# A change to a kernel

A Trainium2 kernel in raw Bass. Each change is traced through the code before it is run; then its result is given, and at the end why.

## The inputs

From the reference program:

~~~python
D_MODEL = 1024
BATCH = 1
SEQ = 256
DEPTH = 2
GRID_W = 64
CTX_LEN = 256
QBLK = 128
ROPE_THETA = 10000.0
EPS = 1e-6
NEG = -1e30
DH = 64
N_BRANCH = 4
BR_WIDTH = 8 * DH
H_A = 8
Q_LORA = 256
KV_LORA = 128
NOPE_A = 64
ROPE_A = 32
V_A = 64
H_B = 8
KV_B = 2
WINDOW = 128
H_C = 8
KH_MAX = 8
KW = 16
H_D = 8
KV_D = 2
D_FF = 256 * (-(-8 * D_MODEL // (3 * 256)))
MOD_CHUNKS = 6
IN_SPLITS = (
    ('a_cq', Q_LORA), ('a_ckv', KV_LORA), ('a_kr', ROPE_A),
    ('b_q', H_B * DH), ('b_k', KV_B * DH), ('b_v', KV_B * DH),
    ('c_q', H_C * DH), ('c_k', H_C * DH), ('c_v', H_C * DH),
    ('d_q', H_D * DH), ('d_k', KV_D * DH), ('d_v', KV_D * DH),
    ('gate', N_BRANCH * D_MODEL),
)
IN_COLS = sum(w for _, w in IN_SPLITS)
kernel_name = 'hybrid_gated_mixer_dit'
_drawn_inputs = setup_inputs
def setup_inputs(seed: int = 0) -> dict:
    key = jax.random.key(seed)
    ks = jax.random.split(key, 23)
    f32 = jnp.float32
    def nrm(k, shape, std):
        return jax.random.normal(k, shape, f32) * std
    def gain(k, n):
        return 1.0 + 0.05 * jax.random.normal(k, (DEPTH, n), f32)
    L = DEPTH
    return {
        'x': nrm(ks[0], (BATCH, SEQ, D_MODEL), 1.0),
        'c': nrm(ks[1], (BATCH, D_MODEL), 1.0),
        'ctx': nrm(ks[2], (BATCH, CTX_LEN, D_MODEL), 1.0),
        'c_ctx': nrm(ks[3], (D_MODEL,), 1.0),
        'w_mod': nrm(ks[4], (L, D_MODEL, MOD_CHUNKS * D_MODEL), 0.5 * D_MODEL ** -0.5),
        'b_mod': nrm(ks[5], (L, MOD_CHUNKS * D_MODEL), 0.02),
        'g_pre_mix': gain(ks[6], D_MODEL),
        'g_post_mix': gain(ks[7], D_MODEL),
        'g_pre_ffn': gain(ks[8], D_MODEL),
        'g_post_ffn': gain(ks[9], D_MODEL),
        'w_in': nrm(ks[10], (L, D_MODEL, IN_COLS), D_MODEL ** -0.5),
        'g_a_q': gain(ks[11], Q_LORA),
        'g_a_kv': gain(ks[12], KV_LORA),
        'w_a_uq': nrm(ks[13], (L, Q_LORA, H_A * (NOPE_A + ROPE_A)), Q_LORA ** -0.5),
        'w_a_ukv': nrm(ks[14], (L, KV_LORA, H_A * (NOPE_A + V_A)), KV_LORA ** -0.5),
        'sink_b': nrm(ks[15], (L, H_B), 0.5),
        'rpb_c': nrm(ks[16], (L, H_C, 2 * KH_MAX - 1, 2 * KW - 1), 0.2),
        'g_d_q': gain(ks[17], DH),
        'g_d_k': gain(ks[18], DH),
        'w_branch': nrm(ks[19], (L, N_BRANCH, BR_WIDTH, D_MODEL), BR_WIDTH ** -0.5),
        'w_out': nrm(ks[20], (L, D_MODEL, D_MODEL), D_MODEL ** -0.5),
        'w_ffn_in': nrm(ks[21], (L, D_MODEL, 2 * D_FF), D_MODEL ** -0.5),
        'w_ffn_out': nrm(ks[22], (L, D_FF, D_MODEL), D_FF ** -0.5),
    }
def setup_inputs(seed=0):
    import zlib
    import numpy as np
    out = dict(_drawn_inputs(seed))
    spreads = {}
    factors = {'g_pre_mix': 3.043,
     'g_post_ffn': 2.845,
     'g_a_q': 8.0,
     'g_a_kv': 4.893,
     'sink_b': 64.0,
     'rpb_c': 6.678,
     'g_d_q': 8.0,
     'g_d_k': 8.0}
    for name, (base, spread) in spreads.items():
        noise = np.random.default_rng([zlib.crc32(name.encode()), seed]).standard_normal(out[name].shape)
        drawn = base * np.exp(spread * noise) if base else spread * noise
        out[name] = jnp.asarray(drawn.astype(out[name].dtype))
    for name, factor in factors.items():
        out[name] = (out[name] * factor).astype(out[name].dtype)
    return out
~~~

## The kernel

This version passes the check below. Parts that the changes do not touch are left out, as marked.

~~~python
from contextlib import ExitStack
import math
import numpy as np
import concourse.bass as bass
from concourse import mybir
ALU = mybir.AluOpType
ACT = mybir.ActivationFunctionType
F32 = mybir.dt.float32
F32R = mybir.dt.float32r
AX_X = mybir.AxisListType.X
P = 128
DEPTH, D, SEQ, CTX, DFF, DH = 2, 1024, 256, 256, 2816, 64
NTOK = SEQ + CTX
KT = D // P
# ... lines 15 to 18 left out
QL, KVL, NOPE, ROPE = 256, 128, 64, 32
DA = NOPE + ROPE
# ... lines 21 to 38 left out
SET_PLACES = {('A', 5): (0, 0, 0, 0, .34), ('A', 7): (0, 0, 0, 0, .34, .5, .5), ('B', 7): (0, .1, .2, .35, .35, .6, .7),
              ('B', 20): (-.3, -.3, -.3, -.3, -.3, 0, 0, 0, 0, 0, 0, .34, .34, .4, .4, .4, .67, .67, .67, .67),
# ... lines 41 to 54 left out
for _n, _w in (('ident', 128), ('ones', 1), ('power', 8), ('rotB', 128), ('cosB', 256), ('sinB', 256),
# ... lines 56 to 69 left out
FARENA = 4096
RINGS = {'acc': 3, 'raw': 3, 'rawk': 1, 'tmp': 2, 'fil': 2, 'gate0': 14, 'gate': 8, 'gate2': 8, 'Q': 2, 'K': 2, 'V': 2, 'S': 2, 'P': 2, 'Pn': 2, 'T': 1,
         'PT': 2, 'pv': 1, 'w': W_RING, 'load': L_RING, 'merge': 1, 'spare': 1, 'b3': 1, 'b4': 1, 'bias': 2, 'tab': 2, 'small': 2, 'mod': 2, 'mod1': 4, 'modf': 1}
SIGNALS = {
    'pe': {
        'cin': ('c_turned',), 'par': ('par_turned',), 'xin': ('xin_turned',), 'mod0': ('mod0_pe',), 'mod0sum': (),
# ... lines 76 to 82 stand in the diff
        'un0': ('x_normed',), 'ysq': ('ysq_done',), 'hsq': ('hsq_done',), 'rowput': (), 'rowget': (), 'apA': ('ap_full', 'ap_hi'),
        'evac': ('raw_ready',), 'evacsq': ('rawsq_ready',), 'qks': ('op_hi',), 'vs': ('v_hi',), 'vas': ('va_hi',), 'tab': (), 'bias': ('bias_hi',),
        'ex': ('exp_done',), 'exB': ('exp_done',), 'sinkex': ('sink_done',), 'trs': ('pt_hi',), 'ov': ('o_hi',), 'gsig': ('gate_tanh',),
        'ms': ('m_hi',), 'fsig': ('ffn_sig',), 'fh': ('hid_hi',)},
    'dve': {
        'cin': ('c_silu', 'c_done'), 'mod0': ('mod0_dve',), 'xevd': ('xin_right',), 'mod0add': ('mod0_shift', 'mod0_scale'),
# ... lines 89 to 100 stand in the diff
          'dve': {'stat': 'widen', 'modadd': 'modbias', 'rope': 'ropeadd', 'ropeA': 'ropeaddA', 'mxB': 'sinkmin', 'ov': 'ovadd'}}
LATER = {
    'act': {'qks': 1, 'ysq': -0.5, 'gsig': -1, 'ms': 3.5, 'evac': -0.5},
    'dve': {'un_b': 0.5, 'gmul': -1, 'ystat': -0.5, 'bias': -3.5, 'split': 0.5, 'qks': 0.5, 'ovadd': 0.5, 'ms': 3.5,
        'rope': -0.5, 'vs': 0.5},
    'pool': {'rope': -2, 'gacc': 3},
    'pe': {'bcast': 0.5, 'sc': 2, 'vtr': 0.5},
# ... lines 108 to 170 left out
class Plan:
    def __init__(self):
        self.steps, self.tile = [], {}
        self.slot, self.freed, self.users = {}, {}, {r: [] for r in RINGS}
# ... lines 175 to 179 left out
    def step(self, kind, key, **facts):
        self.steps.append((kind, key, facts))
        self.made.update((name, key) for engine in SIGNALS for name in raised(engine, kind))
# ... lines 183 to 185 left out
    def take(self, ring, key, *frees):
        users = self.users[ring]
        n = RINGS[ring]
        self.slot[ring, key] = len(users) % n
        self.freed[ring, key] = users[-n] if len(users) >= n else ()
        users.append(frees)
    def gemm(self, key, pieces, src, kt_of, rows, n, frees, need=(), ring='acc'):
        self.take(ring, key, *frees)
# ... lines 194 to 198 left out
    def columns(self, kind, key, f):
        if kind in ('mm', 'mm_a', 'mm_b'):
# ... lines 201 to 204 left out
        if kind in ('gmm', 'gmm_a', 'gmm_b'):
            at = f['side'] * SEQ
            return sum(3 * ((SEQ if f['both'] and kind != 'gmm' else n) - at + 32) for *_, n in self.tile[key[0]]['members'] if at < n)
        if kind in ('ym', 'ym_a', 'ym_b'):
            return 3 * (HALF + 32) * len(f['tts'])
        if kind in ('tr', 'bcast', 'xin', 'vtr'):
# ... lines 211 to 213 left out
        if kind in ('sc', 'va_a', 'va_b'):
            return 3 * 544
        if kind == 'sc2':
            u, _, side, _ = key
            return 3 * 544 + 900 + ((4 * 288 if u[1] == 'C' else 320) if side == 'x' and u[1] in 'BC' else 0)
        if kind == 'pv':
            return 2 * (4 if key[2] == 'x' else 2) * 288
        if kind == 'modsum':
# ... lines 222 to 228 stand in the diff
        begin, seconds, later = self.clock[self.settled], SECOND.get(engine, {}), LATER[engine]
        out = []
        for i, (kind, key, f) in enumerate(self.steps):
            if kind == 'split' and (engine, key in self.on_pool) in (('dve', True), ('pool', False)):
                continue
            for part in (kind, seconds.get(kind)):
# ... lines 235 to 245 left out
def win_pieces(l, name, c0, cols=P, halves=None):
    starts = [OFF[name] + h * DH for h in halves] if halves else [OFF[name] + c0]
    return [dict(w='w_in', l=l, row=4 * j, nk=4, cols=cols, starts=starts) for j in range(2)]
def build_plan():
    p = Plan()
    S = p.steps
    def norm_stat(nm, srcs, nh, dim, n, frees):
        p.take('acc', ('stat', nm), ('stat_mean', nm))
        p.step('stat', nm, srcs=srcs, nh=nh, dim=dim, n=n)
        p.take('acc', ('bc', nm), *frees)
        p.step('bcast', nm, n=n)
    def group(key, members, pieces, of):
        p.tile[key] = dict(pieces=pieces, members=members, of=of)
        for k, ring, frees, c0, cols, n in members:
            p.take(ring, k, *frees)
            p.tile[k] = dict(group=key, ring=ring, rows=cols, n=n)
    def normed(key, l, which, side, cols, bank=None):
        p.take('fil', ('ap', key), ('ap_lo', key))
# ... lines 264 to 294 left out
    def begin(nm, l, which, first, nts, hooks):
        both = nts > 2
# ... lines 297 to 311 left out
        def low(i):
# ... lines 313 to 324 left out
        for i, (kind, side, kt) in enumerate(parts):
# ... lines 326 to 365 left out
    for l in range(DEPTH):
# ... lines 367 to 375 left out
        if l == 0:
            for kt in range(KT + 1):
                if kt < KT and kt != 4:
                    normed((nm, 0, kt), 0, 0, None, NTOK)
                if kt:
                    p.step('apB', (nm, 0, kt - 1), side=None, cols=NTOK)
# ... lines 382 to 384 left out
                    if kt == 4:
                        first_columns(1)
                        normed((nm, 0, kt), 0, 0, None, NTOK)
# ... lines 388 to 391 left out
        def proj(name, key, n, c0=0, cols=P, halves=None, frees=(), need=None):
            return p.gemm(key, win_pieces(l, name, c0, cols, halves), 'U', lambda j: range(4 * j, 4 * j + 4), cols, n,
                          frees, need or {})
        units = [('A', h, [h]) for h in range(8)] + [('B', j, [j, j + 4]) for j in range(4)] \
# ... lines 396 to 412 left out
        def pieces_then(make, cost, count=2):
            steps = []
            def first():
                steps.extend(halved(make()))
                S.append(steps.pop(0))
            return [(cost / 2, first)] + [(cost / 2, lambda: S.append(steps.pop(0)))] * (2 * count - 1)
        def chain(key, kind, n, make, ring, gen, free, rows=P, g=None):
            out = pieces_then(make, piece_cost(n, 2), 1) if kind == 'A' else pieces_then(make, piece_cost(n))
# ... lines 421 to 426 stand in the diff
            def stat():
                p.take('acc', ('stat', key), ('stat_mean', key))
                p.step('stat', key, srcs=[key], nh=2, dim=DH, n=n)
            def gain():
                p.take('acc', ('bc', key), ('normed', key))
                p.step('bcast', key, n=n)
                p.step('gn', key, bc=key, n=n, g=g)
# ... lines 434 to 439 stand in the diff
                p.take('tmp', ('rope', key), ('roped', key))
                p.step('rope', key)
            def store():
                p.take(ring, gen, free)
                p.step('qks', key, src='acc' if kind == 'C' else 'raw', rows=(0, rows), n=n, dst=(ring, gen))
            if kind != 'C':
                out.append((0, evac))
            if kind == 'D':
                out += [(2 * n, stat), (4 * n, gain)]
            if kind != 'C':
                out.append((0 if kind == 'A' else TURN, rotate))
            return out + [(0, store)]
        def v_chain(key, gen, free, make):
            out = []
            def evac():
                p.take('raw', key, ('v_turned', key))
                p.step('evac', key, rows=(0, P), n=NTOK)
            def turn():
                p.take('acc', ('vtr', key), ('v_lo', key))
                p.step('vtr', key)
# ... lines 460 to 464 left out
        def projection(u):
            _, b, j = u
            gen = kgen[u]
            qfree = ('scores', last_item[u])
            kfree = ('scores', last_item['K', gen])
            vfree = ('pv_done', last_item['K', gen][:3])
            if b == 'A':
                key, qkey = (l, 'A', 'k', j // 2), (l, 'A', 'q', j)
# ... lines 473 to 475 left out
                def kstore(h):
                    own = (l, 'A', h)
                    p.take('K', own, ('scores', last_item['K', own]))
                    p.step('qks', (l, 'A', 'kh', h), src='acc', of=key, rows=(h % 2 * DH, h % 2 * DH + NOPE), n=NTOK, dst=('K', own))
                qs = chain(qkey, 'A', nq, lambda: p.gemm(
                    qkey, [dict(w='uq', l=l, h=j)], 'cq', lambda _: range(2), DR, nq, [('roped', qkey)],
                    {0: [('op_lo', cq[1]), ('op_lo', cq[0])]}), 'Q', u, qfree, rows=DA)
                return qs if j % 2 else [*qs, (piece_cost(NTOK, 1), both), (0, lambda: kstore(j)), (0, lambda: kstore(j + 1))]
            low = b.lower()
            halves = [j, j + 4] if b in 'BD' else None
# ... lines 486 to 496 stand in the diff
            if b == 'C':
                return vs[:5] + ks + qs + vs[5:]
            if b == 'B':
                return ks[:5] + qs[:4] + [ks[5], qs[4], qs[5], ks[6], qs[6]] + vs
            k_raw, k_sum, k_norm, k_rot, k_store = ks[4:]
            q_raw, q_sum, q_norm, q_rot, q_store = qs[4:]
            v_raw, v_turn, v_store = vs[4:]
            return ks[:4] + [k_raw, *qs[:2], k_sum, *qs[2:4], q_raw, k_norm, q_sum, q_norm, k_rot, k_store, q_rot, q_store] \
                + vs[:4] + [v_raw, v_turn, v_store]
        def bias_steps(u, i):
            if i == 0:
                p.take('bias', u, ('scores', last_item[u]))
# ... lines 509 to 512 left out
        def emit(item_no):
# ... lines 514 to 522 left out
            if k < len(items):
                it = items[k]
                if it[0][1] == 'A':
                    p.take('S', it, ('exp_done', it))
                    p.step('sc', it)
                elif it[1] == first_head[it[0]]:
# ... lines 529 to 531 left out
                    p.step('sc2', it, other=other)
                    p.step('second', other)
# ... lines 534 to 536 left out
                p.step('mxB' if it[0][1] == 'B' else 'mx', it)
        def exponent(k):
            p.step('exB' if items[k][0][1] == 'B' else 'ex', items[k])
# ... lines 540 to 871 left out
        ks = [(l, f) for f in range(2)]
# ... lines 873 to 908 left out
    use = []
    for kind, key, _ in S:
        if kind in ('mm', 'mm_a', 'gmm', 'gmm_a', 'ym', 'ym_a', 'va_a') and key not in p.used:
            p.used.add(key)
            use.append(key)
    for key in use:
# ... lines 915 to 921 left out
    order, done, begun, used = [], 0, set(), set()
# ... lines 923 to 938 left out
    for kind, key, f in order:
# ... lines 940 to 945 left out
        for i, key in enumerate(keys):
# ... lines 947 to 955 left out
def build(nc, x, c, ctx, c_ctx, w_mod, b_mod, g_pre_mix, g_post_mix, g_pre_ffn, g_post_ffn, w_in, g_a_q, g_a_kv,
          w_a_uq, w_a_ukv, sink_b, bias_rows, g_d_q, g_d_k, w_branch, w_out, w_ffn_in, w_ffn_out, consts, out):
    plan = build_plan()
    tile = plan.tile
    weights = dict(w_in=w_in, w_mod=w_mod, w_branch=w_branch, w_out=w_out, w_ffn_in=w_ffn_in, w_ffn_out=w_ffn_out)
    count, total = {}, {}
    queue = {engine: plan.queue(engine) for engine in SIGNALS}
    for engine in SIGNALS:
        for kind, key, _ in queue[engine]:
# ... lines 965 to 970 left out
    for what, key in plan.loads:
# ... lines 972 to 982 left out
    with ExitStack() as es:
        def sb(name, shape, dt=F32):
            return es.enter_context(nc.sbuf_tensor(name, shape, dt))
        sem = {name: es.enter_context(nc.semaphore(name)) for name in total}
        load_sem = [es.enter_context(nc.semaphore(f"load{k}")) for k in range(L_RING)]
# ... lines 988 to 1021 left out
        tmp = sb("tmp", [P, 2, NTOK])
# ... lines 1023 to 1034 left out
        sc = sb("sc", [P, 2, KT])
# ... lines 1036 to 1039 left out
        stat = sb("stat", [P, 6, 8])
# ... lines 1041 to 1044 left out
        bank = [es.enter_context(nc.psum_tensor(f"bank{i}", [P, 512], F32)) for i in range(8)]
        def const(name, rows_=P):
            return C[0:rows_, CONST[name][0]:CONST[name][1]]
# ... lines 1048 to 1059 left out
        def y_wait(eng, nmo, dh, tt):
            g = tile['y', nmo, dh]
            key, end = ('y', nmo, dh), len(g['pieces']) - 1
            if tt == g['nts'] - 1:
                eng.wait_ge(sem['piece_used'], count['piece_used', (key, end)])
# ... lines 1065 to 1068 left out
        def acc(key):
            if ('spare', key) in plan.slot:
                return bank[5]
            return bank[6] if ('merge', key) in plan.slot else bank[plan.slot['acc', key]]
# ... lines 1073 to 1083 left out
        def raw(key):
            if ('rawk', key) in plan.slot:
                return Y[:, BT_AT:BT_AT + NTOK]
            at = RAW_AT + plan.slot['raw', key] * NTOK
            return Y[:, at:at + NTOK]
# ... lines 1089 to 1131 left out
        def last_piece(key):
            of = tile[key].get('group', key)
            return of, len(tile[of]['pieces']) - 1
# ... lines 1135 to 1142 left out
        def split_places(eng, key, f):
# ... lines 1144 to 1146 left out
            if f['src'] == 'acc':
                of = f.get('of', key)
                eng.wait_ge(sem['piece_used'], count['piece_used', last_piece(of)])
# ... lines 1150 to 1167 left out
        def v_ready(eng, l, tt):
            if tt == NTOK // P - 1:
                eng.wait_ge(sem['piece_used'], count['piece_used', (('va', l), 0)])
# ... lines 1171 to 1200 left out
        def _(sp):
# ... lines 1202 to 1223 left out
            for at, (what, key) in enumerate(plan.loads):
# ... lines 1225 to 1250 left out
                done = load_sem[plan.slot['load', key]]
                l = pc['l']
                if pc['w'] == 'uq':
                    h = pc['h']
                    head = dst.rearrange("p (k m) -> p k m", k=2)
                    sp.dma_start(head[:, :, 0:DA], w_a_uq[l, :, h * DA:(h + 1) * DA].rearrange("(k p) m -> p k m", p=P)).then_inc(done, 16)
                    for i, c0 in enumerate(SWAP):
                        at = h * DA + NOPE + c0
                        sp.dma_start(head[:, :, DA + 8 * i:DA + 8 * (i + 1)],
                                     w_a_uq[l, :, at:at + 8].rearrange("(k p) m -> p k m", p=P)).then_inc(done, 16)
                elif pc['w'] == 'ukv':
                    h0, h1 = pc['heads']
                    sp.dma_start(dst.rearrange("p (h m) -> p h m", m=DH),
                                 w_a_ukv[l].rearrange("p (h m) -> p h m", m=P)[:, h0:h1, pc['at']:pc['at'] + DH]).then_inc(done, 16)
                else:
                    w = weights[pc['w']][l, pc['b']] if 'b' in pc else weights[pc['w']][l]
                    r0 = pc['row'] * P
                    if pc.get('b') == 2:
                        c0 = pc['starts'][0]
                        by_head = w[:, c0:c0 + P].rearrange("(r t p) m -> r p t m", r=2, p=DH)
                        for r in range(2):
                            sp.dma_start(dst[r * DH:(r + 1) * DH, :].rearrange("p (t m) -> p t m", t=4), by_head[r]).then_inc(done, 16)
                        continue
                    if 'swap' in pc:
                        n = pc['cols'] - ROPE
                        sp.dma_start(dst[:, 0:n], w[r0:r0 + P, 0:n]).then_inc(done, 16)
                        for i, c0 in enumerate(SWAP):
                            at = pc['swap'] + c0
                            sp.dma_start(dst[:, n + 8 * i:n + 8 * (i + 1)], w[r0:r0 + P, at:at + 8]).then_inc(done, 16)
                        continue
                    m = pc['cols'] // len(pc['starts'])
                    for i, c0 in enumerate(pc['starts']):
                        sp.dma_start(dst.rearrange("p (k m) -> p k m", k=pc['nk'])[:, :, i * m:(i + 1) * m],
                                     w[r0:r0 + pc['nk'] * P, c0:c0 + m].rearrange("(k p) m -> p k m", p=P))\
                            .then_inc(done, 16)
# ... lines 1286 to 1292 left out
        def _(pool):
            for kind, key, f in queue['pool']:
                if kind in ('stat', 'mstat'):
                    m = f['n'] // P * f['nh']
                    pool.wait_ge(sem['stat_mean'], count['stat_mean', key])
                    if count['stat_rstd', key] > 1 and ('stat_wide', key) in count:
                        pool.wait_ge(sem['stat_wide'], count['stat_wide', key] - 1)
                    if count['stat_rstd', key] == 1:
                        pool.wait_ge(s_first, 16)
                    pool.tensor_tensor(stat[:, 1, 0:m], stat[:, 0, 0:m], const('power')[:, 0:m],
                                       ALU.pow).then_inc(sem['stat_rstd'], 1)
                elif kind in ('ystat', 'hstat'):
                    a, tt = kind[0], key[1]
                    at = 0 if a == 'y' else 3
                    pool.wait_ge(sem[a + '_mean'], count[a + '_mean', key])
                    pool.tensor_tensor(row_stat[:, at + 2, tt:tt + 1], row_stat[:, at + 1, tt:tt + 1],
                                       const('power')[:, 0:1], ALU.pow).then_inc(sem[a + '_rstd'], 1)
# ... lines 1310 to 1315 stand in the diff
                                       ALU.mult).then_inc(sem['rope_cos'], 1)
                elif kind == 'bias':
                    u, i = key
                    pool.wait_ge(sem['bias_full'], count['bias_full', key])
                    pool.wait_ge(sem['bias_hi'], count['bias_hi', key])
                    pool.tensor_tensor(bias_r(u, i, 1), Y[:, BT_AT:BT_AT + 384], bias_r(u, i, 0).bitcast(F32),
                                       ALU.subtract).then_inc(sem['bias_lo'], 1)
                elif kind == 'den':
# ... lines 1324 to 1328 left out
                    pool.tensor_tensor(prob('Pn', key).rearrange("p (m k) -> p m k", m=m),
                                       prob('P', key).rearrange("p (m k) -> p m k", m=m),
                                       small[:, plan.slot['small', key], 10:10 + m].unsqueeze(2).to_broadcast([P, m, w]),
                                       ALU.mult).then_inc(sem['prob_ready'], 1)
# ... lines 1333 to 1341 left out
                elif kind == 'gacc':
# ... lines 1343 to 1349 left out
                    pool.tensor_tensor(a, a, fil[:, plan.slot['fil', ('gate', key)], 0:f['n']],
                                       ALU.add).then_inc(sem['gate_acc'], 1)
# ... lines 1352 to 1359 left out
        def _(act):
            for kind, key, f in queue['act']:
# ... lines 1362 to 1383 left out
                elif kind == 'xsq':
# ... lines 1385 to 1387 left out
                    act.activation(fil[:, :, :].rearrange("p a b -> p (a b)"), H[:, key, :], ACT.Square,
                                   accum_out=stat[:, 5, key:key + 1]).then_inc(sem['x_squares'], 1)
                elif kind == 'un0':
                    act.wait_ge(sem['stat_rstd'], count['stat_rstd', (0, 'pre_mix')])
                    act.activation(Y[:, key * D:(key + 1) * D], H[:, key, :], ACT.Copy,
                                   scale=stat[:, 1, key:key + 1]).then_inc(sem['x_normed'], 1)
# ... lines 1394 to 1422 left out
                elif kind == 'apA':
# ... lines 1424 to 1436 left out
                    else:
                        done = 'xin_right' if kt % 2 else 'xin_left'
                        act.wait_ge(sem[done], count[done, kt])
# ... lines 1440 to 1447 left out
                elif kind in ('evac', 'evacsq'):
                    r0, r1 = f['rows']
                    n = f['n']
                    act.wait_ge(sem['piece_used'], count['piece_used', last_piece(key)])
                    src = acc(key)[r0:r1, 0:n]
                    if kind == 'evac':
                        for name, k_ in plan.freed.get(('raw', key), ()):
                            act.wait_ge(sem[name], count[name, k_])
                        act.activation(raw(key)[r0:r1, 0:n], src, ACT.Copy).then_inc(sem['raw_ready'], 1)
# ... lines 1457 to 1465 left out
                elif kind == 'vs':
                    act.wait_ge(sem['v_turned'], count['v_turned', key])
# ... lines 1468 to 1517 left out
                elif kind == 'ov':
                    act.wait_ge(sem['pv_done'], count['pv_done', key[-1]])
                    u = key[0][0]
                    if u[1:] in (('C', 0), ('D', 0)):
                        done = ('up', (u[0], KT - 1, 'CD'.index(u[1])))
                        act.wait_ge(sem['piece_used'], count['piece_used', (done, 0)])
                    hi, _, main, _ = o_places(key)
                    act.activation(hi, main, ACT.Copy).then_inc(sem['o_hi'], 1)
                elif kind == 'gsig':
                    n = f['n']
                    act.wait_ge(sem['piece_used'], count['piece_used', last_piece(('gate', key))])
# ... lines 1529 to 1538 left out
                elif kind == 'fsig':
                    n = f['n']
                    act.wait_ge(sem['piece_used'], count['piece_used', last_piece(('fa', key))])
# ... lines 1542 to 1551 left out
        def _(dve):
            for kind, key, f in queue['dve']:
# ... lines 1554 to 1577 left out
                elif kind == 'mod0add':
                    dve.wait_ge(sem['par_done'], count['par_done', 0])
                    dve.wait_ge(sem['mod0_sum'], count['mod0_sum', key])
                    for part, name in ((1, 'mod0_scale'), (0, 'mod0_shift')):
                        c0 = KT * part + 4 * key
                        dve.tensor_tensor(mod[:, 0, c0:c0 + 4, :],
                                          mod0_bank[:, 2 * c0:2 * c0 + 8].rearrange("p (c s) -> p c s", s=2),
                                          par[:, 0, c0:c0 + 4].unsqueeze(2).to_broadcast([P, 4, 2]),
                                          ALU.add).then_inc(sem[name], 1)
                elif kind == 'coef0':
# ... lines 1588 to 1590 left out
                    dve.scalar_tensor_tensor(out=coef[:, 0, 0, k0:k0 + 4, :], in0=mod[:, 0, KT + k0:KT + k0 + 4, :], scalar=1.0,
                                             in1=par[:, 0, 48 + k0:52 + k0].unsqueeze(2).to_broadcast([P, 4, 2]),
                                             op0=ALU.add, op1=ALU.mult).then_inc(sem['coef0_ready'], 1)
# ... lines 1594 to 1629 left out
                elif kind == 'modadd':
# ... lines 1631 to 1634 left out
                    dve.tensor_reduce(mod[:, l, c0:c1, 0:ns], sums[:, 0:(c1 - c0) * ns * P].rearrange("p (c s k) -> p c s k", s=ns, k=P),
                                      AX_X, ALU.add).then_inc(sem['mod_total'], 1)
                elif kind == 'modbias':
# ... lines 1638 to 1641 left out
                    dve.tensor_tensor(mod[:, l, c0:c1, 0:ns], mod[:, l, c0:c1, 0:ns],
                                      par[:, l, c0:c1].unsqueeze(2).to_broadcast([P, c1 - c0, ns]),
                                      ALU.add).then_inc(sem['mod_ready'], 1)
# ... lines 1645 to 1659 left out
                elif kind in ('stat', 'mstat'):
# ... lines 1661 to 1665 left out
                        dve.wait_ge(sem[f['after'][0]], count[f['after']])
                        sums = stat[:, 5, :]
                    if count['stat_mean', key] > 1:
                        dve.wait_ge(sem['stat_rstd'], count['stat_rstd', key] - 1)
                    dve.tensor_scalar(stat[:, 0, 0:m], sums[:, 0:m], 1.0 / f['dim'], EPS, ALU.mult,
                                      ALU.add).then_inc(sem['stat_mean'], 1)
                elif kind == 'widen':
                    m, w = f['n'] // P * f['nh'], P // f['nh']
                    dve.wait_ge(sem['stat_rstd'], count['stat_rstd', key])
                    if count['rstd_bcast', key] > 1:
                        dve.wait_ge(sem['rstd_bcast'], count['rstd_bcast', key] - 1)
                    dve.tensor_copy(wide[:, 0:f['n']].rearrange("p (m w) -> p m w", w=w),
                                    stat[:, 1, 0:m].unsqueeze(2).to_broadcast([P, m, w])).then_inc(sem['stat_wide'], 1)
# ... lines 1679 to 1687 left out
                elif kind == 'ysum':
                    nmo, tt = key
                    dve.wait_ge(sem['ysq_done'], count['ysq_done', (nmo, 0, tt)])
                    dve.tensor_scalar(row_stat[:, 0, tt:tt + 1], y_sums[:, 0, tt:tt + 1], 1.0 / D, EPS, ALU.mult,
                                      ALU.add).then_inc(sem['y_first'], 1)
                elif kind == 'ystat':
# ... lines 1694 to 1696 left out
                    dve.scalar_tensor_tensor(out=row_stat[:, 1, tt:tt + 1], in0=y_sums[:, 1, tt:tt + 1], scalar=1.0 / D,
                                             in1=row_stat[:, 0, tt:tt + 1], op0=ALU.mult,
                                             op1=ALU.add).then_inc(sem['y_mean'], 1)
                elif kind == 'hn':
                    nmo, tt, dh = key
                    dve.wait_ge(sem['y_rstd'], count['y_rstd', (nmo, tt)])
# ... lines 1703 to 1705 left out
                    dve.scalar_tensor_tensor(out=htok(tt, dh), in0=ytok(tt, dh), scalar=row_stat[:, 2, tt:tt + 1],
                                             in1=htok(tt, dh), op0=ALU.mult, op1=ALU.add).then_inc(sem['h_new'], 1)
                elif kind == 'hsum':
                    nmo, tt = key
                    dve.wait_ge(sem['hsq_done'], count['hsq_done', (nmo, tt, 0)])
                    dve.tensor_scalar(row_stat[:, 3, tt:tt + 1], h_sums[:, 0, tt:tt + 1], 1.0 / D, EPS, ALU.mult,
                                      ALU.add).then_inc(sem['h_first'], 1)
                elif kind == 'hstat':
# ... lines 1714 to 1716 left out
                    dve.scalar_tensor_tensor(out=row_stat[:, 4, tt:tt + 1], in0=h_sums[:, 1, tt:tt + 1], scalar=1.0 / D,
                                             in1=row_stat[:, 3, tt:tt + 1], op0=ALU.mult,
                                             op1=ALU.add).then_inc(sem['h_mean'], 1)
                elif kind in ('un_a', 'un_b'):
                    nmo, tt = key
                    dh, name = (0, 'un_left') if kind == 'un_a' else (1, 'un_right')
                    dve.wait_ge(sem['h_rstd'], count['h_rstd', key])
                    dve.tensor_scalar(ytok(tt, dh), htok(tt, dh), row_stat[:, 5, tt:tt + 1], None,
                                      ALU.mult).then_inc(sem[name], 1)
                elif kind == 'apB':
# ... lines 1727 to 1729 left out
                    dve.tensor_tensor(U[1][:, kt, to:to + f['cols']], fil[:, plan.slot['fil', ('ap', key)], 0:f['cols']],
                                      U[0][:, kt, to:to + f['cols']].bitcast(F32), ALU.subtract).then_inc(sem['ap_lo'], 1)
                elif kind == 'gn':
# ... lines 1733 to 1735 left out
                    dve.wait_ge(sem['raw_ready'], count['raw_ready', key])
                    dve.scalar_tensor_tensor(out=raw(key)[:, 0:n], in0=raw(key)[:, 0:n], scalar=par[:, l, col:col + 1],
                                             in1=acc(('bc', f['bc']))[:, 0:n], op0=ALU.mult,
                                             op1=ALU.mult).then_inc(sem['normed'], 1)
                elif kind == 'rope':
                    dve.wait_ge(sem['rotated'], count['rotated', key])
                    for name, k_ in plan.freed['tmp', ('rope', key)]:
                        dve.wait_ge(sem[name], count[name, k_])
                    dve.tensor_tensor(tmp[:, plan.slot['tmp', ('rope', key)], 0:SEQ], acc(('rot', key))[:, 0:SEQ], const('sinB'),
                                      ALU.mult).then_inc(sem['rope_sin'], 1)
                elif kind == 'ropeadd':
                    dve.wait_ge(sem['rope_sin'], count['rope_sin', key])
# ... lines 1748 to 1753 stand in the diff
                    dve.tensor_tensor(turned, turned, const('sinA')[DA:DR], ALU.mult).then_inc(sem['rope_sin'], 1)
                elif kind == 'ropeaddA':
                    dve.wait_ge(sem['rope_sin'], count['rope_sin', key])
                    dve.wait_ge(sem['rope_cos'], count['rope_cos', key])
                    at = raw(key)[NOPE:DA, 0:SEQ]
                    dve.tensor_tensor(at, acc(key)[DA:DR, 0:SEQ], at, ALU.add).then_inc(sem['roped'], 1)
                elif kind == 'qks':
                    places = split_places(dve, key, f)
                    dve.wait_ge(sem['op_hi'], count['op_hi', key])
                    for hi, lo, src in places:
                        ins = dve.scalar_tensor_tensor(out=lo, in0=src, scalar=put_on(key, f), in1=hi.bitcast(F32), op0=ALU.mult,
                                                       op1=ALU.subtract) if f['dst'][0] == 'Q' else \
                            dve.tensor_tensor(lo, src, hi.bitcast(F32), ALU.subtract)
                    ins.then_inc(sem['op_lo'], 1)
# ... lines 1768 to 1777 left out
                elif kind == 'bias':
# ... lines 1779 to 1783 left out
                    dve.scalar_tensor_tensor(
                        out=Y[:, BT_AT:BT_AT + 384].rearrange("p (j c) -> p j c", j=6),
                        in0=tab[:, k, :].rearrange("p (j c) -> p j c", j=6), scalar=-1.0,
                        in1=const('maskC').unsqueeze(1).to_broadcast([P, 6, GRID]), op0=ALU.mult,
                        op1=ALU.add).then_inc(sem['bias_full'], 1)
                elif kind in ('mx', 'mxB'):
# ... lines 1790 to 1793 left out
                    dve.wait_ge(sem['scores'], count['scores', key])
# ... lines 1795 to 1830 left out
                elif kind == 'ovadd':
                    _, lo, _, rest = o_places(key)
                    dve.wait_ge(sem['o_rest'], count['o_rest', key])
                    dve.tensor_tensor(lo, rest, lo.bitcast(F32), ALU.add).then_inc(sem['o_lo'], 1)
                elif kind == 'gmul':
# ... lines 1836 to 1838 left out
                    dve.wait_ge(sem['piece_used'], count['piece_used', last_piece(('up', key))])
# ... lines 1840 to 1845 left out
                    dve.scalar_tensor_tensor(out=dst, in0=gate_tile(key)[:, 0:n], scalar=1.0,
                                             in1=acc(('up', key))[:, 0:n], op0=ALU.add,
                                             op1=ALU.mult).then_inc(sem['gate_mul'], 1)
# ... lines 1849 to 1855 left out
                elif kind == 'fsig':
# ... lines 1857 to 1859 left out
                    dve.tensor_tensor(t, t, acc(('fa', key))[:, 0:n], ALU.mult).then_inc(sem['ffn_silu'], 1)
                elif kind == 'fh':
                    n = f['n']
                    dve.wait_ge(sem['ffn_silu'], count['ffn_silu', key])
                    dve.wait_ge(sem['piece_used'], count['piece_used', last_piece(('fb', key))])
                    for name, k_ in plan.freed['fil', ('ffn', key)]:
                        dve.wait_ge(sem[name], count[name, k_])
                    dve.tensor_tensor(fil[:, plan.slot['fil', ('ffn', key)], 0:n],
                                      tmp[:, plan.slot['tmp', ('ffn', key)], 0:n], acc(('fb', key))[:, 0:n],
                                      ALU.mult).then_inc(sem['ffn_h'], 1)
        @block.tensor
        def _(pe):
# ... lines 1872 to 1876 left out
            for kind, key, f in queue['pe']:
# ... lines 1878 to 1894 left out
                elif kind in ('mm', 'mm_a', 'mm_b'):
# ... lines 1896 to 1914 left out
                    if kind != 'mm_a':
                        ins.then_inc(sem['piece_used'], 1)
# ... lines 1917 to 1964 left out
                elif kind in ('ym', 'ym_a', 'ym_b'):
# ... lines 1966 to 1982 left out
                    if kind != 'ym_a':
                        ins.then_inc(sem['piece_used'], 1)
# ... lines 1985 to 1998 left out
                elif kind in ('gmm', 'gmm_a', 'gmm_b'):
# ... lines 2000 to 2020 left out
                    for part in parts:
                        pe.wait_ge(sem['ap_lo'], count['ap_lo', (nm, part, kt)])
# ... lines 2023 to 2025 left out
                    if kind != 'gmm_a':
                        ins.then_inc(sem['piece_used'], 1)
# ... lines 2028 to 2033 left out
                    ins.then_inc(sem['rstd_bcast'], 1)
                elif kind == 'rot':
                    for name, k_ in plan.freed['acc', ('rot', key)]:
                        pe.wait_ge(sem[name], count[name, k_])
                    ready = 'normed' if f['normed'] else 'raw_ready'
# ... lines 2039 to 2044 stand in the diff
                    pe.wait_ge(sem['raw_ready'], count['raw_ready', key])
                    for tt in range(4):
                        ins = pe.transpose(acc(('vtr', key))[:, tt * P:(tt + 1) * P], raw(key)[:, tt * P:(tt + 1) * P], ident)
                    ins.then_inc(sem['v_turned'], 1)
                elif kind == 'sc':
                    u, h, side, qt = key
                    pe.wait_ge(sem['op_lo'], count['op_lo', (u[0], 'A', 'q', u[2])])
                    pe.wait_ge(sem['op_lo'], count['op_lo', (u[0], 'A', 'kh', u[2])])
                    pe.wait_ge(sem['op_lo'], count['op_lo', (u[0], 'kr')])
                    for name, k_ in plan.freed['S', key]:
                        pe.wait_ge(sem[name], count[name, k_])
                    q = [staged('Q', u, a)[0:DA, :] for a in range(2)]
# ... lines 2057 to 2064 left out
                    ins.then_inc(sem['scores'], 1)
                elif kind == 'sc2':
# ... lines 2067 to 2070 left out
                    pe.wait_ge(sem['op_lo'], count['op_lo', (l, b, 'q', j)])
                    pe.wait_ge(sem['op_lo'], count['op_lo', (l, b, 'k', gen[2])])
# ... lines 2073 to 2075 left out
                    q, k = ([staged(ring, gen_, a) for a in range(2)] for ring, gen_ in (('Q', u), ('K', gen)))
                    halves = (slice(0, DH), slice(DH, P))
                    biased = side == 'x' and b in 'BC'
                    for t in range(1 if side == 'x' else 2):
                        qs = slice(qt * P, (qt + 1) * P) if side == 'x' else slice(SEQ + t * P, SEQ + (t + 1) * P)
                        ks = slice(0, NTOK) if side == 'x' else slice(SEQ, NTOK)
                        to = slice(0, NTOK) if side == 'x' else slice(t * CTX, (t + 1) * CTX)
                        for i, (qa, ka) in enumerate(((0, 0), (0, 1), (1, 0))):
                            for it, r in zip(both, halves):
                                ins = pe.matmul(s_bank(it)[:, to], q[qa][r, qs], k[ka][r, ks], start=i == 0,
                                                stop=i == 2 and not biased, skip_group_check=biased)
                                if i == 2 and not biased and t == (0 if side == 'x' else 1):
                                    ins.then_inc(sem['scores'], 1)
                    for i, it in enumerate(both if biased else ()):
# ... lines 2090 to 2100 left out
                        ins.then_inc(sem['scores'], 1)
                elif kind in ('va_a', 'va_b'):
# ... lines 2103 to 2107 left out
                        pe.wait_ge(sem['op_lo'], count['op_lo', (l, 'ckv')])
                        pe.wait_ge(sem['w_hi'], count['w_hi', key])
                        pe.wait_ge(sem[plan.lo[key]], count[plan.lo[key], key])
                    three(acc(('va', l, tt))[:, :], [operand('ckv', a, 0, NTOK)[:, tt * P:(tt + 1) * P] for a in range(2)],
                          [w_slice(key, a, 0) for a in range(2)], True, True)\
                        .then_inc(sem['va_done' if kind == 'va_a' else 'piece_used'], 1)
# ... lines 2114 to 2139 left out
def constant_table():
# ... lines 2141 to 2144 left out
    def rope(d, rows_):
        half = d // 2
        inv = 10000.0 ** (-np.arange(half // 2, dtype=np.float64) * 2.0 / half)
        cos, sin, rot = np.ones((d, SEQ)), np.zeros((d, SEQ)), np.zeros((d, d))
# ... lines 2149 to 2157 left out
    cos, sin, rot = rope(DH, P)
# ... lines 2159 to 2161 left out
    cos, sin, rot = rope(ROPE, DA)
# ... lines 2163 to 2169 left out
    c0 = np.clip(qc - KWIN // 2, 0, GRID - KWIN)
# ... lines 2171 to 2203 left out
~~~

## The check

Each version is built for the chip and then run in the instruction-level simulator with its race detector on. The run must end, and the outputs must be finite and agree with the reference within bounds. A version can fail by a data race, a semaphore race, a deadlock, NaN or inf, wrong values, a read of memory that it has not written, or a refusal by the build. The simulator fills memory that was never written with NaN and refuses most reads of bytes that still belong to an earlier tile.

## Change 1, to the kernel above

~~~diff
--- before.py
+++ after.py
@@ -76,7 +76,7 @@
         'mod0turn': ('mod0_sum',), 'init': (), 'mm': ('piece_used',), 'mm_a': (), 'mm_b': ('piece_used',),
         'gmm': ('piece_used',), 'gmm_a': (), 'gmm_b': ('piece_used',), 'ym': ('piece_used',), 'ym_a': (), 'ym_b': ('piece_used',),
         'yend': ('y_done',), 'warm': (), 'modsum': ('mod_sum',), 'ut': ('u_turned',), 'stat': ('stat_sum',), 'bcast': ('rstd_bcast',),
-        'rot': ('rotated',), 'vtr': ('v_turned',), 'sc': ('scores',), 'sc2': ('scores',), 'second': ('scores',),
+        'rot': ('rotated',), 'rotB': ('rotatedB',), 'vtr': ('v_turned',), 'sc': ('scores',), 'sc2': ('scores',), 'second': ('scores',),
         'tr': ('p_turned',), 'pv': ('pv_done',), 'va_a': ('va_done',), 'va_b': ('piece_used',)},
     'act': {
         'cin': ('c_sig',), 'mod0row': ('mod0_row',), 'init': (), 'xev': ('xin_left',), 'split': ('w_hi',), 'xsq': ('x_squares',),
@@ -89,12 +89,12 @@
         'coef0': ('coef0_ready',), 'init': (), 'par': ('par_done',), 'split': ('w_lo_dve',), 'modw': ('mod_first', 'mod_acc'),
         'modadd': ('mod_total',), 'modbias': ('mod_ready',), 'coef': ('coef_ready',), 'mstat': ('stat_mean',), 'stat': ('stat_mean',), 'widen': ('stat_wide',),
         'yg': ('y_scaled',), 'ysum': ('y_first',), 'ystat': ('y_mean',), 'hn': ('h_new',), 'hsum': ('h_first',), 'hstat': ('h_mean',),
-        'un_a': ('un_left',), 'un_b': ('un_right',), 'apB': ('ap_lo',), 'gn': ('normed',), 'rope': ('rope_sin',), 'ropeadd': ('roped',), 'ropeA': ('rope_sin',), 'ropeaddA': ('roped',),
+        'un_a': ('un_left',), 'un_b': ('un_right',), 'apB': ('ap_lo',), 'gn': ('normed',), 'rope': ('rope_sin',), 'ropeadd': ('roped',), 'ropeB': ('rope_sin',), 'rotB': ('roped',), 'ropeA': ('rope_sin',), 'ropeaddA': ('roped',),
         'qks': ('op_lo',), 'vs': ('v_lo',), 'vas': ('va_lo',), 'bias': ('bias_full',), 'mx': ('min_ready',), 'mxB': ('min_ready',),
         'sinkmin': ('least_ready',), 'sinksum': ('sum_ready',), 'den': ('rec_ready',), 'trs': ('pt_lo',), 'ov': ('o_rest',),
         'ovadd': ('o_lo',), 'gmul': ('gate_mul',), 'ms': ('m_lo',), 'fsig': ('ffn_silu',), 'fh': ('ffn_h',)},
     'pool': {
-        'stat': ('stat_rstd',), 'mstat': ('stat_rstd',), 'ystat': ('y_rstd',), 'hstat': ('h_rstd',), 'rope': ('rope_cos',), 'ropeA': ('rope_cos',),
+        'stat': ('stat_rstd',), 'mstat': ('stat_rstd',), 'ystat': ('y_rstd',), 'hstat': ('h_rstd',), 'rope': ('rope_cos',), 'ropeA': ('rope_cos',), 'ropeB': ('rope_cos',),
         'bias': ('bias_lo',), 'den': ('prob_ready',), 'split': ('w_lo_pool',), 'gacc': ('gate_acc',), 'fh': ('hid_lo',)},
 }
 SECOND = {'act': {'exB': 'sinkex'},
@@ -222,7 +222,7 @@
             return 262 * f['sides'] * MOD_COLS // P
         if kind == 'stat':
             return 540 * f['n'] // P * len(f['srcs'])
-        if kind == 'rot':
+        if kind in ('rot', 'rotB'):
             return 4 * SEQ
         return f['times'] * 288 if kind == 'warm' else 0
     def queue(self, engine):
@@ -421,6 +421,9 @@
             def evac():
                 p.take('raw', key, ('op_hi', key), ('op_lo', key))
                 p.step('evac', key, rows=(0, rows), n=n)
+                if kind == 'B':
+                    p.take('tmp', ('rope', key), ('rotatedB', key))
+                    p.step('ropeB', key)
                 if kind == 'D':
                     p.take('fil', key, ('stat_sum', key))
                     p.step('evacsq', key, rows=(0, rows), n=n)
@@ -434,6 +437,10 @@
             def rotate():
                 if kind == 'A':
                     p.step('ropeA', key)
+                    return
+                if kind == 'B':
+                    p.take('acc', ('rot', key), ('roped', key))
+                    p.step('rotB', key)
                     return
                 p.take('acc', ('rot', key), ('rope_sin', key))
                 p.step('rot', key, normed=kind == 'D')
@@ -486,11 +493,13 @@
             own = j * P if b == 'C' else 0
             done = 'op_lo' if b == 'C' else 'rawsq_ready' if b == 'D' else 'raw_ready'
             qkey, nkey, vkey = ((l, b, x, j) for x in 'qkv')
+            def turned(k):
+                return [('rope_sin', k)] if b == 'B' else []
             qs = chain(qkey, b, nq, lambda: proj(low + '_q', qkey, nq, c0=j * P, halves=halves,
-                                                 frees=[(done, qkey)]), 'Q', u, qfree, g=(l, 83))
+                                                 frees=[(done, qkey)] + turned(qkey)), 'Q', u, qfree, g=(l, 83))
             if gen != u and j:
                 return qs
-            ks = chain(nkey, b, NTOK, lambda: proj(low + '_k', nkey, NTOK, c0=own, frees=[(done, nkey)]),
+            ks = chain(nkey, b, NTOK, lambda: proj(low + '_k', nkey, NTOK, c0=own, frees=[(done, nkey)] + turned(nkey)),
                        'K', gen, kfree, g=(l, 84))
             vs = v_chain(vkey, gen, vfree, lambda: proj(low + '_v', vkey, NTOK, c0=own,
                                                            frees=[('raw_ready', vkey)]))
@@ -1310,6 +1319,9 @@
                 elif kind == 'rope':
                     pool.wait_ge(sem['rotated'], count['rotated', key])
                     pool.tensor_tensor(raw(key)[:, 0:SEQ], raw(key)[:, 0:SEQ], const('cosB'), ALU.mult).then_inc(sem['rope_cos'], 1)
+                elif kind == 'ropeB':
+                    pool.wait_ge(sem['raw_ready'], count['raw_ready', key])
+                    pool.tensor_tensor(raw(key)[:, 0:SEQ], raw(key)[:, 0:SEQ], const('cosB'), ALU.mult).then_inc(sem['rope_cos'], 1)
                 elif kind == 'ropeA':
                     pool.wait_ge(sem['raw_ready'], count['raw_ready', key])
                     pool.tensor_tensor(raw(key)[0:DA, 0:SEQ], raw(key)[0:DA, 0:SEQ], const('cosA', DA),
@@ -1748,6 +1760,17 @@
                     dve.wait_ge(sem['rope_cos'], count['rope_cos', key])
                     dve.tensor_tensor(raw(key)[:, 0:SEQ], raw(key)[:, 0:SEQ], tmp[:, plan.slot['tmp', ('rope', key)], 0:SEQ],
                                       ALU.add).then_inc(sem['roped'], 1)
+                elif kind == 'ropeB':
+                    dve.wait_ge(sem['piece_used'], count['piece_used', last_piece(key)])
+                    for name, k_ in plan.freed['tmp', ('rope', key)]:
+                        dve.wait_ge(sem[name], count[name, k_])
+                    dve.tensor_tensor(tmp[:, plan.slot['tmp', ('rope', key)], 0:SEQ], acc(key)[:, 0:SEQ], const('sinB'),
+                                      ALU.mult).then_inc(sem['rope_sin'], 1)
+                elif kind == 'rotB':
+                    dve.wait_ge(sem['rotatedB'], count['rotatedB', key])
+                    dve.wait_ge(sem['rope_cos'], count['rope_cos', key])
+                    dve.tensor_tensor(raw(key)[:, 0:SEQ], acc(('rot', key))[:, 0:SEQ], raw(key)[:, 0:SEQ], ALU.add)\
+                        .then_inc(sem['roped'], 1)
                 elif kind == 'ropeA':
                     dve.wait_ge(sem['raw_ready'], count['raw_ready', key])
                     turned = acc(key)[DA:DR, 0:SEQ]
@@ -2039,6 +2062,12 @@
                     pe.wait_ge(sem[ready], count[ready, key])
                     pe.matmul(acc(('rot', key))[:, 0:SEQ], const('rotB'), raw(key)[:, 0:SEQ],
                               start=True, stop=True).then_inc(sem['rotated'], 1)
+                elif kind == 'rotB':
+                    for name, k_ in plan.freed['acc', ('rot', key)]:
+                        pe.wait_ge(sem[name], count[name, k_])
+                    pe.wait_ge(sem['rope_sin'], count['rope_sin', key])
+                    pe.matmul(acc(('rot', key))[:, 0:SEQ], const('rotB'), tmp[:, plan.slot['tmp', ('rope', key)], 0:SEQ],
+                              start=True, stop=True).then_inc(sem['rotatedB'], 1)
                 elif kind == 'vtr':
                     for name, k_ in plan.freed['acc', ('vtr', key)]:
                         pe.wait_ge(sem[name], count[name, k_])
~~~

### Trace

1. Hunks in order.
- SIGNALS pe: new kind `rotB` raises the new semaphore `rotatedB`.
- SIGNALS dve and pool: dve `ropeB` raises `rope_sin`, dve `rotB` raises `roped`, pool `ropeB` raises `rope_cos`.
- `columns`: `rotB` costs `4 * SEQ`, like `rot`.
- `evac`: kind B takes a `tmp` slot freed by `rotatedB` and emits step `ropeB` straight after step `evac`.
- `rotate`: kind B takes an `acc` bank for `('rot', key)` freed by `roped` and emits `rotB`.
- `projection`: the B q and k banks gain the free `('rope_sin', key)`.
- pool `ropeB`: `raw(key)` times `cosB` in place, after `raw_ready`.
- dve `ropeB`: `tmp = acc(key) * sinB`; dve `rotB`: `raw = acc(rot) + raw`.
- pe `rotB`: matmul of `const('rotB')` with the `tmp` slot into `acc(('rot', key))`.

2. New readers of the projection bank. `acc(key)` is `bank[plan.slot['acc', key]]`, a `[P, 512]` F32 tensor. That is 512 × 4 = 2048 bytes per partition, one whole PSUM bank. For a B q or k chain two steps now read it. The act step `evac` runs `act.activation(raw(key)[r0:r1, 0:n], src, ACT.Copy)` with `src = acc(key)[r0:r1, 0:n]`. For B, `rows=P`, so it reads partitions 0 to 127. Columns are 0:512 for k (`NTOK`) and 0:nq for q. The dve step `ropeB` reads `acc(key)[:, 0:SEQ]`, partitions 0 to 127, columns 0 to 255. Both cover all four quadrants of the same bank, and both read column 0 onward.

3. Does anything order these two reads? The waits printed for act `evac` are `piece_used` at `last_piece(key)` and the frees of `('raw', key)`, which are `op_hi` and `op_lo` of the key three takes back in the ring of 3. The waits of dve `ropeB` are `dve.wait_ge(sem['piece_used'], count['piece_used', last_piece(key)])` and the frees of `('tmp', ('rope', key))`, those of the user two takes back. Both steps are released by the same `piece_used` value from TensorE. The dve step has no wait on `raw_ready` of its key, and the act step has no wait on `rope_sin` of its key.

4. Can an indirect chain supply the order? In the B order `ks[:5] + qs[:4] + [ks[5], qs[4], qs[5], ks[6], qs[6]] + vs`, the sequence for j = 0 is k pieces, k evac, q pieces, k rotate, q evac, q rotate, k store, q store. The `tmp` slot for k waits on the free of an earlier user, if there is one, that for q on the user before k, if there is one, and that for the next q (j = 1) on `rotatedB` of k. `rotatedB` of k follows `rope_sin` of k, an earlier key; it says nothing of the act copy of the current key. On dve, `rotB` of k sits before `ropeB` of q and waits on `rope_cos` of k, hence `raw_ready` of k, again the wrong key. LATER has `'evac': -0.5` for act and no entry for `ropeB`; a shift changes only the place in a queue and is no semaphore between engines. An earlier dve wait covering this key's evac would need an act signal raised after it to be queued ahead of `ropeB`. The placing code in `queue` is left out. The two steps are adjacent in the plan and no printed line gives such a wait, for any of the five B keys per layer. The reads stand unordered.

5. Is a read beside a read a fault? The Trainium skill, page "PSUM — Partial Sum Buffer", states that two different engines on one bank and quadrant at once raise the collision error, a ScalarE read with a VectorE read included, and that colliding readers mostly get wrong data. It asks for guarding by bank and quadrant. The neighbouring `ropeA` on dve has that guard, `dve.wait_ge(sem['raw_ready'], count['raw_ready', key])`, before it touches `acc(key)`; the new `ropeB` lacks it. This is a PSUM bank conflict with no ordering edge, first met at the B k chain of layer 0.

6. Reuse of the projection bank. Frees are now `raw_ready` and `rope_sin` of the key, so the next TensorE writer in the ring of 3 waits for both readers, provided the gemm waits on all of `plan.freed`; those lines are left out. `rope_sin` of k is raised by `ropeB`, whose own waits are on earlier steps only, so no cycle forms there.

7. The `tmp` slot. dve writes columns 0:256 of the `[P, 2, NTOK]` buffer and TensorE reads the same 256 columns after `pe.wait_ge(sem['rope_sin'], count['rope_sin', key])`. The slot is released by `rotatedB`, attached to the matmul itself. With two slots, k takes one and q the other; the third user waits for `rotatedB` of k, which is emitted earlier in the plan. Written before read, released after read.

8. `raw(key)` in SBUF. act writes it and raises `raw_ready`; pool multiplies after that wait; dve `rotB` adds after `rope_cos` and `rotatedB`. TensorE no longer reads `raw` for a B q or k key, so with the `raw_ready` wait in its place the dropped pool wait on `rotated` leaves nothing unguarded. The `qks` waits inside `split_places` are partly left out; `roped` is still raised once per B key, now by `rotB`.

9. The rotation bank. pe `rotB` waits on the frees of its slot, writes with `start=True, stop=True`, 256 columns within the 512 of a bank. Its only reader is dve `rotB`, after `rotatedB`, and `roped` frees it. One engine at a time touches this bank.

10. Operands and counts. Each new dve instruction has one PSUM input and one SBUF input, all starting at partition 0, all F32. The pool instruction is SBUF only. The matmul has F32 `const('rotB')` and F32 `tmp`. `rope_sin`, `rope_cos`, `roped` and `rotatedB` each keep a single raising engine, with counts formed from `queue[engine]`, so a wait value names one increment. `SECOND` has no entry for `ropeB` or `rotB`, so no extra part is emitted.

11. Values. The old form is R(x)·sin, the new form R(x·sin). They agree when `sinB` is equal on the two rows that R exchanges. `inv` has `half // 2` frequencies, 16 for d = 64, which fits pairs sharing one angle, with the sign held in `rot`. The lines that fill `sin` and `rot` are left out, so this stays unsettled; an error here would show only in the final comparison.

12. Weighing. Steps 6 to 10 close on printed waits. Step 11 is open and would be met last. Steps 3 to 5 show ScalarE and VectorE reading one PSUM bank, released by one semaphore value, with nothing between them; the missing edge exists on every schedule, while actual overlap in time depends on the queues. The forecast is a failure by PSUM bank conflict at dve `ropeB` against act `evac`.

Verdict before the run: it fails with a data race (chance of passing: 17 in 100).

### Result

The version failed with a data race.

~~~text
PsumBankConflict: PSUM bank conflict (core 0): Activation READ(bank0) and the earlier DVE READ(bank0) both use PSUM bank 0, partitions 0-31, and nothing orders them: the earlier instruction is DVE instruction #200 and engine Activation is only synchronized with DVE instructions through #198.
Prior Instruction I-8674 : DVE TensorTensor wait:S[piece_used]>=46 out=[dt.float32@tmp_set:[[1024, 128], [1, 256]]] in=[dt.float32@bank0_set:[[512, 128], [1, 256]], dt.float32@C_set+521:[[1355, 128], [1, 256]]] op=AluOpType.mult  update:S[rope_sin]++1
Current Instruction I-4160 : ACT Activation wait:S[op_lo]>=16 out=[dt.float32@Y_set+1024:[[4096, 128], [1, 512]]] in=[dt.float32@bank0_set:[[512, 128], [1, 512]], 0, 1, 0] func=ActivationFunctionType.Copy  update:S[raw_ready]++1
~~~

## Trying a fix

Step 3 found this fault: dve `ropeB` (#200) waits only `piece_used` 46, and act `evac` waits `op_lo` 16, both reading bank0. The repair needs one edge between these reads; a `raw_ready` wait on dve supplies it, as in `ropeA`, without holding back act's early `evac`.

~~~diff
--- before.py
+++ after.py
@@ -1763,4 +1763,5 @@
                 elif kind == 'ropeB':
                     dve.wait_ge(sem['piece_used'], count['piece_used', last_piece(key)])
+                    dve.wait_ge(sem['raw_ready'], count['raw_ready', key])
                     for name, k_ in plan.freed['tmp', ('rope', key)]:
                         dve.wait_ge(sem[name], count[name, k_])
~~~

The wait puts every act copy of a B key before the dve product, so the two bank reads cannot overlap. The new risk is a cycle, should `evac` need an `op_lo` queued behind `ropeB`; for this key the message shows DVE already up to #198 seen by Activation, and `evac` is placed half a unit early, so that is unlikely. The unprinted `sinB` and `rot` rows remain the larger doubt, in the final comparison. Chance of passing: 80 in 100.

The patched version passed the check.

The run confirms that the `raw_ready` wait orders the pair and closes no cycle; it was not run on a chip. The patch cures the fault and gives up the overlap of the two bank reads. That `evac` stands half a unit early rests on the left-out placing code in `queue`. The printed code shows no second place to mend.

## Why change 1 failed

The rule that decides the case comes from the Trainium skill, "PSUM — Partial Sum Buffer": two engines on one bank and quadrant at once collide, a read against a read included. Before the change `evac` was the only reader of a B projection bank, so no order between readers was needed. On a chip, overlapping reads would raise the collision error and mostly return wrong data, by that page; not run.

The trace in hindsight. The forecast was right, and steps 3 and 5 decided it. One detail of step 3 is too wide: the frees of a `raw` slot are not always `op_hi` and `op_lo`, since `v_chain` takes its slot with `('v_turned', key)`. Either way they belong to an earlier key, so the conclusion stands. Step 4 rested on the left-out placing code in `queue`; the message confirms that no indirect wait covered the pair it names. Steps 6 and 8 rested on left-out waits, and step 11 left open whether `sinB` is equal on exchanged rows. The patched version keeps all those lines and passed, which settles the three doubts for the simulator check. The message prints neither the layer nor the chain named in step 5.

To carry over. When a change adds a VectorE or ScalarE reader of a PSUM bank that the other engine already reads in the same quadrant, check that a wait, direct or through a chain of other waits, orders one read after the completion of the other. A shared wait on the matmul orders both after TensorE but not against each other.
